# A change to a kernel

A Trainium2 kernel in raw Bass. Each change is traced through the code before it is run; then its result is given, and at the end why.

## The inputs

From the reference program:

~~~python
D_MODEL = 1024
BATCH = 1
SEQ = 512
DEPTH = 1
N_MIXERS = 2
N_HYENA_LAYERS = (DEPTH + N_MIXERS - 1) // N_MIXERS
N_NA_LAYERS = DEPTH // N_MIXERS
GRID_W = 64
RMS_EPS = 1e-6
HY_SHORT_CONV = 3
HY_EMB_DIM = 33
HY_N_BANDS = (HY_EMB_DIM - 1) // 2
HY_FILTER_WIDTH = 64
HY_FAST_DECAY_PCT = 0.3
HY_SLOW_DECAY_PCT = 1.5
HY_DECAY_TARGET = 1e-2
NA_HEADS = 16
NA_HEAD_DIM = D_MODEL // NA_HEADS
NA_KH = 8
NA_KW = 16
FFN_HIDDEN = -(-8 * D_MODEL // (3 * 256)) * 256
DEPTH_2 = 2
CHUNK = 64
N_MEM = 256
A_GROUPS = 4
A_GROUP_DIM = 128
A_WIDTH = A_GROUPS * A_GROUP_DIM
A_BLOCK = 128
FOX_HEADS = 8
FOX_HEAD_DIM = 64
FOX_WIDTH = FOX_HEADS * FOX_HEAD_DIM
Q_BLOCK = 128
POOL_WINDOWS = (2, 4, 8, 16)
POOL_GROUP_DIM = 128
POOL_WIDTH = len(POOL_WINDOWS) * POOL_GROUP_DIM
CONV_WIDTH = 512
CONV_K = 3
MIX_WIDTH = 1024
EVEN_IN = 2 * A_WIDTH + 3 * FOX_WIDTH + FOX_HEADS
ODD_IN = POOL_WIDTH + 3 * CONV_WIDTH
XA_HEADS = 4
XA_HEAD_DIM = 128
XA_WIDTH = XA_HEADS * XA_HEAD_DIM
def setup_inputs(seed=0):
    out = dict(first_inputs(seed))
    for name, value in second_inputs(seed + 1).items():
        if name != "x":
            out[name + "_2"] = value
    return out
def setup_inputs(seed=0):
    import zlib
    import numpy as np
    out = dict(_drawn_inputs(seed))
    spreads = {}
    factors = {'norm_ffn': 2.74,
     'hy_f_b1': 8.0,
     'hy_f_b2': 8.0,
     'hy_f_b3': 8.0,
     'hy_f_freq': 8.0,
     'g_xa_2': 8.0,
     'g_mem_2': 5.503,
     'xa_gq_2': 8.0,
     'xa_gk_2': 8.0,
     'e_g_qn_2': 6.017,
     'e_g_kn_2': 5.236,
     'o_s_pool_2': 2.932}
    for name, (base, spread) in spreads.items():
        noise = np.random.default_rng([zlib.crc32(name.encode()), seed]).standard_normal(out[name].shape)
        drawn = base * np.exp(spread * noise) if base else spread * noise
        out[name] = __import__('jax').numpy.asarray(drawn.astype(out[name].dtype))
    for name, factor in factors.items():
        out[name] = (out[name] * factor).astype(out[name].dtype)
    return out
~~~

## The kernel

This version passes the check below. Parts that the changes do not touch are left out, as marked.

~~~python
import math
from contextlib import ExitStack, contextmanager
import numpy as np
import concourse.bass as bass
from concourse import mybir
P = 128
T = 512
D = 1024
KT = D // P
TT = T // P
FF = -(-(8 * D) // (3 * 256)) * 256
FT = FF // P
M = 256
BLK = 2048
HALF_BLK = BLK // 2
BLK_HALVES = (slice(0, HALF_BLK), slice(HALF_BLK, BLK))
EPS = 1e-6
NEG = -1e30
HEADS, HD = 8, 64
XH, XD = 4, 128
CH = 64
MIXED_AT = 58 * 1024
# ... lines 23 to 25 left out
HALF = D // 2
# ... lines 27 to 31 left out
def param_columns():
    col, at = {}, 0
# ... lines 34 to 69 left out
TAPS_AFTER = {2: (0, 0), 3: (0, 1), 4: (0, 2), 5: (0, 3), 7: (1, 0), 8: (1, 1), 9: (1, 2), 10: (1, 3)}
PAIRS = HEADS // 2
def fox_steps():
    order = [("S", 0, qt) for qt in range(TT)]
    for p in range(PAIRS):
        for qt in range(TT):
# ... lines 76 to 82 stand in the diff
    order, waiting = [], []
    def scores(p, qt):
        order.append(("S", p, qt))
        order.extend(waiting)
        waiting[:] = [("R", p, qt)]
    for qt in range(TT):
        scores(0, qt)
    for p in range(PAIRS):
        for qt in range(TT):
            if p + 1 < PAIRS:
                scores(p + 1, qt)
# ... lines 94 to 100 stand in the diff
class Count:
    def __init__(self, sem, step=1):
        self.sem, self.step, self.n, self.i, self.per = sem, step, 0, None, 0
    def value(self, back=0):
        v = self.step * (self.n - back)
        return v if self.i is None else self.i * (self.step * self.per) + v
    def next(self, k=1):
        self.n += k
        return self.value()
# ... lines 110 to 119 left out
def build(nc, ins, out):
    F32, F32R, I32 = mybir.dt.float32, mybir.dt.float32r, mybir.dt.int32
    ALU = mybir.AluOpType
    ACT = mybir.ActivationFunctionType
    AX = mybir.AxisListType
# ... lines 125 to 127 left out
    def at(name, shape, dtype=F32, offset=None):
# ... lines 129 to 143 left out
    w_raw = [at(f"w_raw{s}", [P, BLK]) for s in range(2)]
    w_hi = [at(f"w_hi{s}", [P, BLK], F32R) for s in range(2)]
    w_lo = [at(f"w_lo{s}", [P, BLK], F32R) for s in range(2)]
    a_at = base[0]
    a_hi = at("a_hi", [P, KT, T], F32R)
    a_lo = at("a_lo", [P, KT, T], F32R)
    tmp_at = base[0]
    tmp = [at(f"tmp{i}", [P, T]) for i in range(5)]
# ... lines 152 to 160 left out
    def par(name, k=0, rows=P):
# ... lines 162 to 170 left out
    put, _ = area()
# ... lines 172 to 182 left out
    e_hi = put("e_hi", [P, TT, HALF], F32R)
    e_lo = put("e_lo", [P, TT, HALF], F32R)
    o_hi = put("o_hi", [P, TT, HALF], F32R)
    o_lo = put("o_lo", [P, TT, HALF], F32R)
    zpad_at = pos[0]
    s_hi = put("s_hi", [P, TT, HALF], F32R)
    s_lo = put("s_lo", [P, TT, HALF], F32R)
# ... lines 190 to 193 left out
    late_h, _ = area(h3_at)
    odd_part = late_h("odd_part", [P, 2, HALF])
    prod = late_h("prod", [P, 2, HALF])
    g_pm = at("g_pm", [P, 2, 2, 2, HALF], offset=tmp_at)
    padded, _ = area(tmp_at)
    zbuf = [padded(f"zpad{j}", [P, T + 2]) for j in range(2)]
    tap_abs = tmp[3:5]
    net, _ = area(zpad_at)
# ... lines 202 to 210 left out
    s_hi = [s_hi, at("s_hi1", [P, TT, HALF], F32R, offset=x_at)]
    s_lo = [s_lo, at("s_lo1", [P, TT, HALF], F32R, offset=x_at + 4 * TT * HALF)]
    x_again = at("x_again", [P, TT, D], offset=zpad_at)
    y_hi, y_lo, y_raw = [], [], []
    e_hi, e_lo, o_hi, o_lo = [[first, at(f"{name}1", [P, TT, HALF], F32R, offset=a_at + 4 * TT * HALF * i)]
                              for i, (name, first) in enumerate((("e_hi", e_hi), ("e_lo", e_lo), ("o_hi", o_hi), ("o_lo", o_lo)))]
    for half, start in enumerate((eo_at, a_at)):
# ... lines 218 to 221 left out
    put, _ = area()
# ... lines 223 to 225 left out
    u_t = put("u_t", [P, 4, T])
    g_tok = put("g_tok", [P, TT, T])
    late, _ = area()
# ... lines 229 to 235 left out
    late, _ = area(v_at)
    q_raw = late("q_raw", [P, TT, T])
# ... lines 238 to 240 left out
    row_small = put("row_small", [P, P])
# ... lines 242 to 245 left out
    late, _ = area(pos[0] + 8192)
    w_sp = late("w_sp", [P, 4, P])
    bs_bc = late("bs_bc", [P, 4, P])
    gate, gate_log = late("gate", [8, T]), late("gate_log", [8, T])
    late, _ = area(pos[0] + 16384 + 8192)
    k_raw = late("k_raw", [P, TT, T])
    ye_hi = put("ye_hi", [P, KT, T], F32R)
    ye_lo = put("ye_lo", [P, KT, T], F32R)
    late, _ = area(tmp_at)
# ... lines 255 to 259 left out
    late, _ = area(a_at)
    pt_hi = [[late(f"pt_hi{i}{b}", [P, 2, 2 + 2 * i, 2 * P], F32R) for b in range(2 - i)] for i in range(2)]
    pt_lo = [[late(f"pt_lo{i}{b}", [P, 2, 2 + 2 * i, 2 * P], F32R) for b in range(2 - i)] for i in range(2)]
    def turned(pt, p, qt, j=None):
# ... lines 264 to 288 left out
    late_x, _ = area(mem_at)
    xo_hi = late_x("xo_hi", [P, XH, T], F32R)
    xo_lo = late_x("xo_lo", [P, XH, T], F32R)
    put, _ = area()
# ... lines 293 to 297 left out
    put, _ = area(region + MIXED_AT)
# ... lines 299 to 301 left out
    acc = ctx.enter_context(nc.psum_tensor("acc", [P, 4, 512], F32))
    aux = ctx.enter_context(nc.psum_tensor("aux", [P, 4, 512], F32))
    def sem(name):
        return ctx.enter_context(nc.semaphore(name))
    raw_ready = [sem(f"raw_ready{s}") for s in range(2)]
    raw_clear = sem("raw_clear")
    w_hi_ready = sem("w_hi_ready")
    w_lo_ready = sem("w_lo_ready")
    w_passed = sem("w_passed")
    acc_ready = sem("acc_ready")
    acc_free = sem("acc_free")
    aux_ready = sem("aux_ready")
    aux_free = sem("aux_free")
    act_input = sem("act_input")
    act_result = sem("act_result")
# ... lines 317 to 332 left out
    in_ident, in_const, in_filter = sem("in_ident"), sem("in_const"), sem("in_filter")
    in_gain, in_param = sem("in_gain"), sem("in_param")
    in_half = [sem(f"in_half{h}") for h in range(2)]
# ... lines 336 to 342 stand in the diff
    assert DOWN[-1][1] == FT
    FOX_BLOCK = 18 + FT + 12 + 11 + 2
    CROSS_BLOCKS = [FOX_BLOCK + 2, FOX_BLOCK + 2 + 8 + FT + 12 + 8 + 4]
    n_blocks = [0]
    block_outs = []
    mark, acc_mark = {}, {}
# ... lines 349 to 375 left out
    def _(pe):
        lo_seen, acc_freed, aux_freed = Count(w_lo_ready), Count(acc_free), Count(aux_free)
        inputs, squares, scaled = Count(pe_input), Count(sq_ready), Count(probs_scaled)
        n_acc, n_aux, scores = [0], [0], [0]
# ... lines 380 to 383 left out
        def open_acc(name=None):
            acc_mark[name] = n_acc[0]
            if n_acc[0] >= 4:
                pe.wait_ge(acc_free, acc_freed.next())
            n_acc[0] += 1
            return acc[:, (n_acc[0] - 1) % 4, :]
        def open_aux(name=None):
            if n_aux[0] >= 4:
                pe.wait_ge(aux_free, aux_freed.next())
            mark[name] = n_aux[0]
            n_aux[0] += 1
            return aux[:, (n_aux[0] - 1) % 4, :]
        def aux_result(name):
            pe.wait_ge(aux_free, mark[name] + 1)
        def operand(k=1):
            pe.wait_ge(pe_input, inputs.next(k))
        def second_half():
            pe.wait_ge(w_lo_ready, lo_seen.next())
        def block_in(k, width, whole=False):
            pe.wait_ge(w_lo_ready, lo_seen.next(2 if whole else 1))
            s = len(block_outs) % 2
            return [w[s][:, 0:k * width].rearrange("p (k c) -> p k c", k=k) for w in (w_hi, w_lo)]
        def exact(o, l_hi, l_lo, r_hi, r_lo, start, stop):
            nc.tensor.matmul(o, l_hi, r_hi, start=start, stop=False)
            nc.tensor.matmul(o, l_hi, r_lo, start=False, stop=False)
            return nc.tensor.matmul(o, l_lo, r_hi, start=False, stop=stop)
        def acc_result(name):
            pe.wait_ge(acc_free, acc_mark[name] + 1)
        def wide_block(r_hi, r_lo, kt=KT, outs=2, between=None, wait_from=KT, n=T, rows=P, name=None,
                       inside=None, each=None, low_from=KT):
            wh, wl = block_in(kt, rows * outs, whole=kt * rows * outs <= HALF_BLK)
            for o in range(outs):
                bank = open_acc((name, o))
                for k in range(kt):
# ... lines 418 to 427 left out
                    cs = slice(o * rows, (o + 1) * rows)
                    last = exact(bank[0:rows, 0:n], wh[:, k, cs], wl[:, k, cs], r_hi[:, k, 0:n], r_lo[:, k, 0:n],
                                 k == 0, k == kt - 1)
                last.then_inc(acc_ready, 1)
# ... lines 432 to 443 stand in the diff
                    for k in range(4):
                        if t == 0 and k == 2:
                            second_half()
                        ts = slice(t * P, (t + 1) * P)
                        last = exact(banks[t], l_hi[:, 4 * b + k, ts], l_lo[:, 4 * b + k, ts], wh[:, k, :], wl[:, k, :],
                                     b == 0 and k == 0, b == 1 and k == 3)
                    if b == 1:
                        last.then_inc(acc_ready, 1)
                if b == 0:
                    last.then_inc(w_passed, 1)
                block_done(tiles if b else 0)
                if between and b == 0:
                    between()
        def stats(sums=sumsq, wait=True):
            if wait:
                pe.wait_ge(acc_free, n_acc[0] - 2)
            bank = open_aux("stats")
            nc.tensor.matmul(bank, ones[:, :], sums[:, :], start=True, stop=True).then_inc(aux_ready, 1)
        def stats_columns(*sums):
# ... lines 463 to 467 left out
            last.then_inc(aux_ready, 1)
        def transposes(name, parts, in_acc=False):
# ... lines 470 to 473 left out
            last.then_inc(acc_ready if in_acc else aux_ready, 1)
        def plain(name, l, r, rows=P, n=T):
            bank = open_aux(name)
            nc.tensor.matmul(bank[0:rows, 0:n], l, r, start=True, stop=True).then_inc(aux_ready, 1)
        def out_projection(r_hi, r_lo, ready=0, after_first=None, low_from=KT):
# ... lines 479 to 506 left out
        def taps(half, n):
# ... lines 508 to 511 left out
            for r in range(2):
# ... lines 513 to 516 left out
                nc.tensor.matmul(bank, h3[:, n * P:(n + 1) * P], f_wout[:, r, :], start=True, stop=True)\
                    .then_inc(aux_ready, 3 if last_taps and r else 1)
# ... lines 519 to 522 left out
        for b in range(12):
            between = {0: x_stats, 1: lambda: layer(1)}.get(b)
            each = (lambda k: x_transposes(k + 3) if k + 3 < KT else None) if b == 0 else None
            if b - 1 in TAPS_AFTER:
                between = lambda b=b: taps(*TAPS_AFTER[b - 1])
            wide_block(a_hi, a_lo, between=between, wait_from=0 if b == 0 else KT, each=each)
            if b == 2:
                layer(2)
        def signal(half, in_acc):
            for t in range(TT):
                par, j = t // 2, t % 2
                transposes(("s", half, t), [s_t[:, 4 * half + ct, 256 * j:256 * (j + 1)]
                                            .rearrange("c (n two) -> c two n", two=2)[:, par, :] for ct in range(4)],
                           in_acc=in_acc)
        def tap_norms():
            pe.wait_ge(tap_sum, 2 * TT)
            for j in range(3):
                open_aux(("no norm", j))
            bank = open_aux("norms")
            for h, sums in enumerate((sumsq, sq)):
                for ct in range(4):
# ... lines 544 to 565 stand in the diff
                pe.wait_ge(y_lo_ready, 2 * (2 * half + j + 1))
                for ct in range(4):
                    cs = slice(ct * P, (ct + 1) * P)
                    for odd in range(2):
                        ns = slice(256 * odd, 256 * (odd + 1))
                        for t in (j, 2 + j):
                            last = exact(banks[ct][:, ns], y_hi[half][:, 4 * odd + t, cs], y_lo[half][:, 4 * odd + t, cs],
                                         inv_hi[:, t, ns], inv_lo[:, t, ns], t == 0 and not odd, t == 3 and odd == 1)
                    if j == 1:
                        last.then_inc(acc_ready if in_acc else aux_ready, 1)
        pe.wait_ge(acc_free, 12)
# ... lines 577 to 583 stand in the diff
        forward("S", 0, 0, False, middle=lambda: signal(1, True))
        forward("G", 0, 1, True)
        forward("S", 0, 1, True)
        pe.wait_ge(eo_ready, 3 * TT)
        pe.wait_ge(late_eo_ready, TT)
        forward("G", 1, 0, False)
# ... lines 590 to 603 left out
        def out_transposes(k, first):
            pe.wait_ge(acc_free, first + k + 1)
            transposes(("out", k), [x[:, k, t * P:(t + 1) * P] for t in range(TT)])
        def swiglu(last=False):
            wide_block(a_hi, a_lo, inside=stats, wait_from=0)
# ... lines 609 to 615 left out
            for pair in range(4):
                banks = []
                for k0, k1 in DOWN:
                    wh, wl = block_in(k1 - k0, 256)
                    for o in range(2):
                        if k0 == 0:
                            banks.append(open_acc())
                        cs = slice(o * P, (o + 1) * P)
# ... lines 624 to 644 left out
        def even_sums():
            pe.wait_ge(acc_free, n_acc[0] - 2)
            stats_columns(sumsq, tmp[4])
        def even_roots():
            operand()
            for first in (40, 44):
# ... lines 651 to 654 left out
                last.then_inc(aux_ready, 1)
        def gmlp(g):
# ... lines 657 to 660 left out
            last.then_inc(aux_ready, 1)
        def gmlps():
            operand()
            pe.wait_ge(g_scaled, TT)
            for g in range(4):
                gmlp(g)
        wide_block(a_hi, a_lo, inside=even_sums, wait_from=0)
        wide_block(a_hi, a_lo, between=even_roots)
        pe.wait_ge(in_even, 16 * 4)
        transposes("w_sp", [w_sp[:, g, :] for g in range(4)])
        token_blocks(a_hi, a_lo, TT, name="g")
        wh, wl = block_in(KT, 8, whole=True)
        bank = open_acc("f")
        open_acc("f spare")
        for k in range(KT):
# ... lines 676 to 699 stand in the diff
                    for j in range(2):
                        cs = slice(HD * j, HD * j + P)
                        last = exact(bank[:, out_cs], v_hi[:, kt, p, cs], v_lo[:, kt, p, cs], hi[:, j, kt, qs], lo[:, j, kt, qs],
                                     kt == 0 and j == 0, kt == kts - 1 and j == 1)
            last.then_inc(aux_ready, 1)
        for what, p, qt in FOX_PE:
            n = P * (qt + 1)
            if what == "S":
# ... lines 708 to 719 left out
                for j in range(2):
                    nc.tensor.matmul(banks[j][:, n - 2 * P:n], ident_r[:, :], mask_r if qt else mask_0,
                                     start=False, stop=True)                        .then_inc(acc_ready, 1)
            elif what == "T":
                pe.wait_ge(probs_scaled, scaled.next(2))
                tiles = [[prob_e[j][qt][:, kt * P:(kt + 1) * P] for kt in range(qt + 1)] for j in range(2)]
                if qt < 2:
                    transposes(("T", p, qt, 0), tiles[0] + tiles[1])
                else:
                    for j in range(2):
                        transposes(("T", p, qt, j), tiles[j])
# ... lines 731 to 733 left out
        banks = [open_acc(("mixed", o)) for o in range(2)]
        for o in range(2):
            cs = slice(o * P, (o + 1) * P)
# ... lines 737 to 745 left out
        for o in range(2):
            cs, k = slice(o * P, (o + 1) * P), KT - 1
# ... lines 748 to 750 left out
        for _ in range(3):
# ... lines 752 to 852 left out
        wide_block(a_hi, a_lo, inside=stats, wait_from=0)
# ... lines 854 to 867 left out
        swiglu(last=True)
    @block.vector
    def _(dve):
        V = nc.vector
        acc_done, acc_read = Count(acc_ready), Count(acc_free)
        aux_done, aux_read = Count(aux_ready), Count(aux_free)
        to_act, from_act, to_pe, steps = Count(act_input), Count(act_result), Count(pe_input), Count(dve_step)
        n_acc, n_aux = [0], [0]
# ... lines 876 to 885 left out
        def step(ins):
            signal_with(ins, steps)
            settle()
        def for_act(ins):
            signal_with(ins, to_act)
        def for_pe(ins):
            signal_with(ins, to_pe)
        def acted(k=1):
            dve.wait_ge(act_result, from_act.next(k))
# ... lines 895 to 899 left out
        def free_acc(ins, again=False):
            signal_with(ins, acc_read)
            if again:
                settle()
# ... lines 904 to 908 left out
        def free_aux(ins, again=False):
            signal_with(ins, aux_read)
            if again:
                settle()
# ... lines 913 to 927 left out
        def root(dst, src, n, scratch, psum=True, last=step, eps=EPS):
            for j, ins in enumerate(inverse_root(dst, src, n, scratch, psum, eps)):
                (last if j == 2 else step)(ins)
# ... lines 931 to 933 left out
        def halve(hi, lo, src, last=for_pe):
            last(V.tensor_tensor(lo, src, hi.bitcast(F32), ALU.subtract))
# ... lines 936 to 946 left out
        def add_square(k, sums, square, last=None):
# ... lines 948 to 952 left out
        def residual(next_gain, after_second=None):
            add = lambda k, bank: V.tensor_tensor(x[:, k, :], x[:, k, :], bank, ALU.add)
            normed_sum(add, next_gain, after_second)
        def normed_sum(add, next_gain, after_second=None):
# ... lines 957 to 1061 left out
        def signal_sums(in_acc, last=for_act):
# ... lines 1063 to 1072 left out
        def products(half, f, in_acc, inside=None):
# ... lines 1074 to 1123 left out
        signal_sums(True, last=step)
# ... lines 1125 to 1176 left out
        for j, ins in enumerate(newton(small[:, 40:48], small[:, 60:68], small[:, 68:76])):
# ... lines 1178 to 1190 left out
        for t in range(TT):
            acted()
            step(V.tensor_reduce(row_small[:, 4 * t:4 * t + 4], tmp[t][:, :].rearrange("p (g c) -> p g c", g=4),
                                 axis=AX.X, op=ALU.add))
# ... lines 1195 to 1198 left out
        dve.wait_ge(acc_free, acc_read.value())
        take_acc()
        f_bank = acc[:, (n_acc[0] - 1) % 4, :]
        take_acc()
        ins = V.tensor_tensor(gate[:, :], f_bank[0:8, :], rstd[0:8, :], ALU.mult)
        ins.then_inc(acc_free, 2)
        acc_read.next(2)
        newest[0] = acc_read
# ... lines 1207 to 1214 stand in the diff
            step(V.tensor_scalar(decay_r[0:8, :], f1, -1.0, None, ALU.mult))
            for r in (32, 96):
                step(V.scalar_tensor_tensor(decay_r[r:r + 8, :], f1, -1.0, decay_r[0:8, :].bitcast(F32), ALU.mult, ALU.subtract))
            for_pe(V.tensor_scalar(decay_r[64:72, :], f1, -1.0, None, ALU.mult))
        def spatial_gate(g):
# ... lines 1220 to 1251 stand in the diff
                acted()
                free_aux(V.scalar_tensor_tensor(lo[:, i, :], bank, gain, hi[:, i, :].bitcast(F32), ALU.mult, ALU.subtract))
# ... lines 1254 to 1268 stand in the diff
        normalized_heads(k_raw, 0, 2)
        normalized_heads(k_raw, 2, 4)
        heads_low(k_hi, k_lo, par("e_g_kn_2"))
        for t in range(TT):
            bank = take_acc()
            acted()
# ... lines 1275 to 1278 left out
        def next_aux():
            dve.wait_ge(aux_ready, aux_done.next())
# ... lines 1281 to 1283 left out
        for what, p, qt in FOX_DVE + [("O", PAIRS - 1, 0)]:
            n = P * (qt + 1)
            if what == "S":
                dve.wait_ge(acc_ready, acc_done.next(2))
# ... lines 1288 to 1292 left out
            elif what == "R":
                dve.wait_ge(acc_free, exp_done[p, qt])
# ... lines 1295 to 1320 left out
        def cross(layer):
# ... lines 1322 to 1332 left out
            for m in range(2):
                scale = small[:, 32 + 4 * m:36 + 4 * m].rearrange("p (h one) -> p h one", one=1).to_broadcast([P, XH, P])
# ... lines 1335 to 1348 left out
            def columns(first):
                bank = take_aux()
                eps, cs = small[:, 72:76], slice(4 * first, 4 * first + 8)
# ... lines 1352 to 1496 left out
    def _(act):
        S = nc.scalar
        evac, results, steps, inputs = Count(acc_free), Count(act_result), Count(act_step), Count(act_input)
        outs_done, passed = Count(acc_ready), Count(w_passed)
        raw = [Count(r, 16) for r in raw_ready]
        n_split = [0]
        def split_next():
            b = n_split[0]
            if b >= len(block_outs):
                return
            act.wait_ge(raw_ready[b % 2], raw[b % 2].next())
            if b >= 2:
                outs = block_outs[b - 2]
                if outs:
                    act.wait_ge(acc_ready, outs_done.next(outs))
                else:
                    act.wait_ge(w_passed, passed.next())
            for half in BLK_HALVES:
                S.activation(w_hi[b % 2][:, half], w_raw[b % 2][:, half], ACT.Copy).then_inc(w_hi_ready, 1)
            n_split[0] += 1
        def result(ins):
            ins.then_inc(act_result, 1)
        def step(ins):
            ins.then_inc(act_step, 1)
            act.wait_ge(act_step, steps.next())
        def given(k=1):
            act.wait_ge(act_input, inputs.next(k))
# ... lines 1524 to 1546 left out
        for k in range(KT):
# ... lines 1548 to 1550 left out
            act.wait_ge(aux_ready, n + 1)
            if k >= 2:
                act.wait_ge(aux_free, n - 1)
            S.activation(tmp[k % 2][:, :], aux[:, n % 4, :], ACT.Square)
            if k == 0:
                act.wait_ge(aux_free, n)
# ... lines 1557 to 1566 left out
        def even_odd_hi(half, n):
            S.activation(e_hi[half][:, n, :], eo[:, 0, n, :], ACT.Copy)
            S.activation(o_hi[half][:, n, :], eo[:, 1, n, :], ACT.Copy).then_inc(eo_hi_ready, 1)
        def tap_halves(half, n):
# ... lines 1571 to 1575 left out
            S.activation(tap_abs[1][:, :], aux[:, last % 4, :], ACT.Abs)                .then_inc(aux_free, 4 if (half, n) == (1, TT - 1) else 2)
            if half == 0:
                even_odd_hi(0, n)
            if (half, n) == (0, TT - 1):
                half_inputs(act, 1)
        for b in range(12):
# ... lines 1582 to 1588 stand in the diff
                    if b - 1 in TAPS_AFTER:
                        tap_halves(*TAPS_AFTER[b - 1])
                row = part * KT + 2 * j + e
                act.wait_ge(z_ready, 2 * b + e + 1)
# ... lines 1593 to 1599 stand in the diff
        def banks_of(name):
            if name in acc_mark:
                act.wait_ge(acc_ready, acc_mark[name] + 1)
                return acc
            act.wait_ge(aux_ready, mark[name] + 1)
            return aux
        def freed(name):
            if name in acc_mark:
                act.wait_ge(acc_free, acc_mark[name] + 1)
            else:
                act.wait_ge(aux_free, mark[name] + 1)
        def signal(half):
# ... lines 1612 to 1615 left out
            result(S.activation(s_hi[half][:, :, :], banks[:, :, :], ACT.Copy))
        def skips(half):
            for ct in range(4):
# ... lines 1619 to 1631 stand in the diff
                if odd:
                    freed(("S", half, f, 3))
                ts = slice(4 * odd + f, 4 * odd + 4, 2)
                S.activation(y_hi[half][:, ts, :], y_raw[half][:, ts, :], ACT.Copy).then_inc(y_hi_ready, 1)
        def gated_high(half, ct):
# ... lines 1637 to 1639 left out
            result(ins_) if half == 0 else ins_.then_inc(c_hi_ready, 1)
# ... lines 1641 to 1643 left out
        odd_copy("G", 0, 0)
        even_odd_hi(1, 2)
        even_odd_hi(1, 3)
        skips(0)
        freed(("G", 0, 0, 3))
        signal(1)
# ... lines 1650 to 1658 stand in the diff
        odd_copy("S", 1, 0)
        spectrum_high(0, 1)
        filter_copy(1, 1, True)
        act.wait_ge(g_summed, 3)
        odd_copy("S", 1, 1)
        for k in range(KT):
            n = mark[("x again", k)]
            act.wait_ge(aux_ready, n + 1)
            S.activation(x[:, k, :], aux[:, n % 4, :], ACT.Copy).then_inc(aux_free, 1)
# ... lines 1668 to 1670 left out
        for half in range(2):
# ... lines 1672 to 1717 left out
        for i, scale in ((0, 0.0), (1, 1.0), (2, 0.0)):
# ... lines 1719 to 1722 left out
        for t in range(TT):
# ... lines 1724 to 1726 left out
            act.wait_ge(acc_ready, n + 1)
            S.activation(g_tok[:, t, :], acc[:, n % 4, :], ACT.Gelu_apprx_tanh, scale=small[:, 40 + t:41 + t]).then_inc(acc_free, 1)
            act.wait_ge(acc_free, n + 1)
# ... lines 1730 to 1732 left out
        for t in range(TT):
            for g in range(4):
                v = g_tok[:, t, g * P:(g + 1) * P]
                ins_ = S.activation(v, v, ACT.Copy, scale=row_small[:, 16 + 4 * t + g:17 + 4 * t + g])
            ins_.then_inc(g_scaled, 1)
        split_next()
        given()
        evac.next(2)
        step(S.activation(tmp[4][0:8, :], gate[:, :], ACT.Abs))
# ... lines 1742 to 1756 stand in the diff
                act.wait_ge(aux_ready, n + 1)
                result(S.activation(hi[:, i, :], aux[:, n % 4, :], ACT.Copy, scale=gain))
        spatial_high(0)
        spatial_high(1)
        split_next()
        raw_squares("q", q_raw, 0, 2)
        spatial_high(2)
# ... lines 1764 to 1771 stand in the diff
        heads_high("k", k_hi, par("e_g_kn_2"))
        split_next()
        for t in range(TT):
            n = acc_mark[("v", t)]
            act.wait_ge(acc_ready, n + 1)
            for j in range(2):
# ... lines 1778 to 1785 stand in the diff
                given()
                for j in range(2):
                    evac.next()
                    i = 2 * qt + j
# ... lines 1790 to 1795 stand in the diff
                    act.wait_ge(aux_ready, m + 1)
                    result(S.activation(turned(pt_hi, p, qt, j), from_bank(aux[:, m % 4, :], qt), ACT.Copy))
            else:
                m = mark[("O", p)]
                act.wait_ge(aux_ready, m + 1)
# ... lines 1801 to 1803 left out
        def memory(layer):
# ... lines 1805 to 1809 left out
            for j in range(4):
                n = mark[("mem", layer, j)]
                act.wait_ge(aux_ready, n + 1)
                for e in range(2):
                    k = 2 * j + e
                    ins_ = S.activation(m_hi[:, k, :], aux[:, n % 4, e * M:(e + 1) * M], ACT.Copy,
                                        scale=par("g_mem_2", 8 * layer + k))
# ... lines 1817 to 1819 left out
        def cross(layer):
            def acc_bank(name):
                n = acc_mark[name]
                act.wait_ge(acc_ready, n + 1)
                return acc[:, n % 4, :]
            def aux_bank(name):
                n = mark[name]
                act.wait_ge(aux_ready, n + 1)
# ... lines 1828 to 1832 left out
            def exponentials(h, parts=(0, 1)):
                for j in parts:
# ... lines 1835 to 1837 left out
                    if h >= 2:
                        for e in range(2):
                            c, m = 4 * h + 2 * j + e, 2 * i + e
                            shifted = S.activation(small[:, 88 + m:89 + m], small[:, 128 + m:129 + m], ACT.Copy,
                                                   scale=small[:, 96 + c:97 + c])
                        step(shifted)
                    for e in range(2):
                        c, s = 4 * h + 2 * j + e, 8 + 4 * (h % 3) + 2 * j + e
                        ins_ = S.activation(xp[h % 3][:, 2 * j + e, :], bank[:, e * M:(e + 1) * M], ACT.Exp,
                                            scale=small[:, 96 + c:97 + c], bias=small[:, 88 + 2 * i + e:89 + 2 * i + e],
# ... lines 1848 to 1862 left out
            for m in range(2):
                bank = aux_bank(("key", layer, m))
                result(S.activation(xk_hi[:, :, m * P:(m + 1) * P], bank.rearrange("p (h c) -> p h c", h=XH), ACT.Copy,
                                    scale=small[:, 1:2]))
# ... lines 1867 to 1875 left out
            for m in range(2):
                act.wait_ge(values_ready, 2 * layer + m + 1)
                result(S.activation(xv_hi[:, m, :], aux[:, mark[("value", layer, m)] % 4, :], ACT.Copy,
                                    scale=small[:, 20 + m:21 + m]))
# ... lines 1880 to 1896 left out
        for j in range(2):
# ... lines 1898 to 1900 left out
            if j == 0:
                for g in range(4):
                    n = mark[("pool", g)]
                    act.wait_ge(aux_ready, n + 1)
# ... lines 1905 to 1915 left out
        swiglu(lambda k: evacuated())
    @block.gpsimd
    def _(pool):
# ... lines 1919 to 1929 stand in the diff
            if n == 0:
                nc.gpsimd.tensor_tensor(sums[:, :], tap_abs[0][:, :], tap_abs[1][:, :], ALU.add).then_inc(tap_sum, 1)
            else:
# ... lines 1933 to 1950 left out
        def spectrum_low(half, f):
            for odd in range(2):
                ts = slice(4 * odd + f, 4 * odd + 4, 2)
                pool.wait_ge(y_hi_ready, y_seen.next())
                nc.gpsimd.tensor_tensor(y_lo[half][:, ts, :], y_raw[half][:, ts, :], y_hi[half][:, ts, :].bitcast(F32),
                                        ALU.subtract).then_inc(y_lo_ready, 1)
        def filter_sums(half, f, freed, marks):
            pool.wait_ge(freed, marks[("G", half, f, 3)] + 1)
# ... lines 1959 to 1972 left out
        for ct in range(4):
            k = 4 + ct
            pool.wait_ge(c_hi_ready, ct + 1)
            nc.gpsimd.tensor_tensor(c_lo[:, k, :], s_t[:, k, :], c_hi[:, k, :].bitcast(F32), ALU.subtract).then_inc(c_lo_ready, 1)
        lo_half(1)
        def lo_blocks(first, end):
            if first % 2:
                lo_half(1)
                first += 1
            if end - first > 1:
                with counted_loop(pool, (end - first) // 2, {hi_seen: 4}):
                    for s in range(2):
                        lo_half(s)
            if end > first and end % 2:
                lo_half(0)
        def scale_heads(h):
            pool.wait_ge(sums_inverted, inverted.next())
            i = 76 + 4 * (h % 3)
# ... lines 1991 to 1997 stand in the diff
                pool.wait_ge(sums_inverted, inverted.next())
# ... lines 1999 to 2004 stand in the diff
            scale_heads(0)
            lo_blocks(block + 5, block + 6)
            scale_heads(1)
            lo_blocks(block + 6, block + 7)
# ... lines 2009 to 2013 left out
    def _(sp):
        lo_seen = Count(w_lo_ready)
        def load(src, k):
            s = n_blocks[0] % 2
            if n_blocks[0] >= 2:
                sp.wait_ge(w_lo_ready, lo_seen.next(2))
# ... lines 2020 to 2101 left out
    arrays, ins = {}, {}
    given = {n: _np.ascontiguousarray(a) for n, a in inputs.items() if not n.startswith("na_")}
    for name, a in {**given, **shape_constants()}.items():
        arrays[f"in_{name}"] = a
        ins[name] = nc.dram_tensor(f"in_{name}", a.shape, _mybir.dt.from_np(a.dtype), kind="ExternalInput").ap()
# ... lines 2107 to 2110 left out
~~~

## The check

Each version is built for the chip and then run in the instruction-level simulator with its race detector on. The run must end, and the outputs must be finite and agree with the reference within bounds. A version can fail by a data race, a semaphore race, a deadlock, NaN or inf, wrong values, a read of memory that it has not written, or a refusal by the build. The simulator fills memory that was never written with NaN and refuses most reads of bytes that still belong to an earlier tile.

## Change 1, to the kernel above

~~~diff
--- before.py
+++ after.py
@@ -76,7 +76,7 @@
             order.append(("T", p, qt))
             if p + 1 < PAIRS:
                 order.append(("S", p + 1, qt))
-            if p and qt == 1:
+            if p and qt == 0:
                 order.append(("O", p - 1, 0))
     return order
 def fox_vector_steps():
@@ -94,7 +94,7 @@
             elif waiting:
                 order.append(waiting.pop())
             order.append(("T", p, qt))
-            if p and qt == 1:
+            if p and qt == 0:
                 order.append(("O", p - 1, 0))
     return order
 FOX_PE, FOX_DVE = fox_steps(), fox_vector_steps()
@@ -336,7 +336,7 @@
     in_even, in_pool = sem("in_even"), sem("in_pool")
     in_x_again = sem("in_x_again")
     in_mem = [sem(f"in_mem{n}") for n in range(2)]
-    g_scaled, raw_scaled = sem("g_scaled"), sem("raw_scaled")
+    g_scaled = sem("g_scaled")
     sums_inverted, probs_scaled = sem("sums_inverted"), sem("probs_scaled")
     values_ready = sem("values_ready")
     DOWN = [(0, 8), (8, 15), (15, 22)]
@@ -432,12 +432,12 @@
                 if between and o == 0:
                     between()
             block_done(outs)
-        def token_blocks(l_hi, l_lo, tiles, name=None, between=None, inside=None):
+        def token_blocks(l_hi, l_lo, tiles, name=None, between=None, inside=None, at=None):
             banks = []
             for b in range(2):
                 wh, wl = block_in(4, 512)
                 for t in range(tiles):
-                    if inside and (b, t) == (0, 2):
+                    if (b, t) == at:
                         inside()
                     if b == 0:
                         banks.append(open_acc((name, t)))
@@ -544,22 +544,23 @@
                     last = nc.tensor.matmul(bank[:, 4 * h + ct:4 * h + ct + 1], sums[:, ct * P:(ct + 1) * P], ones[:, 0:1],
                                             start=True, stop=True)
             last.then_inc(aux_ready, 4)
-        def forward(what, half, f, in_acc, middle=None):
-            for par in range(2):
-                if par and middle:
+        def forward(what, half, f, in_acc, odd_first=True, middle=None):
+            banks = acc if in_acc else aux
+            for i in range(4):
+                par, trig = (1 - i // 2 if odd_first else i // 2), i % 2
+                if i == 2 and middle:
                     middle()
-                for trig in range(2):
-                    name = (what, half, f, 2 * par + trig)
-                    if what == "G":
-                        r_hi, r_lo = [tile[half] for tile in ((e_hi, e_lo), (o_hi, o_lo))[trig]]
-                    else:
-                        r_hi, r_lo = s_hi[half], s_lo[half]
-                    bank = open_acc(name) if in_acc else open_aux(name)
-                    cs = slice(256 * trig + P * f, 256 * trig + P * (f + 1))
-                    for n in (2 * par, 2 * par + 1):
-                        last = exact(bank, fwd_hi[:, n, cs], fwd_lo[:, n, cs], r_hi[:, n, :], r_lo[:, n, :],
-                                     n == 2 * par, n == 2 * par + 1)
-                    last.then_inc(acc_ready if in_acc else aux_ready, 1)
+                name = (what, half, f, i)
+                if what == "G":
+                    r_hi, r_lo = [tile[half] for tile in ((e_hi, e_lo), (o_hi, o_lo))[trig]]
+                else:
+                    r_hi, r_lo = s_hi[half], s_lo[half]
+                open_acc(name) if in_acc else open_aux(name)
+                cs = slice(256 * trig + P * f, 256 * trig + P * (f + 1))
+                for n in (2 * par, 2 * par + 1):
+                    last = exact(banks[:, 2 * par + trig, :], fwd_hi[:, n, cs], fwd_lo[:, n, cs], r_hi[:, n, :], r_lo[:, n, :],
+                                 n == 2 * par, n == 2 * par + 1)
+                last.then_inc(acc_ready if in_acc else aux_ready, 1)
         def inverse(half, in_acc):
             banks = [open_acc(("y", half, ct)) if in_acc else open_aux(("y", half, ct)) for ct in range(4)]
             for j in range(2):
@@ -577,7 +578,7 @@
         signal(0, False)
         fwd_hi, fwd_lo = block_in(TT, 512, whole=True)
         pe.wait_ge(eo_ready, 2 * TT)
-        forward("G", 0, 0, True)
+        forward("G", 0, 0, True, odd_first=False)
         tap_norms()
         aux_result(("s", 0, TT - 1))
         pe.wait_ge(acc_free, 24)
@@ -676,24 +677,26 @@
             last = exact(bank[0:8, :], wh[:, k, :], wl[:, k, :], a_hi[:, k, :], a_lo[:, k, :], k == 0, k == KT - 1)
         last.then_inc(acc_ready, 2)
         block_done(2)
-        token_blocks(a_hi, a_lo, TT, name="q", inside=gmlps)
+        token_blocks(a_hi, a_lo, TT, name="q", inside=gmlps, at=(0, 3))
         def head_transposes(name, raw):
-            pe.wait_ge(raw_scaled, 1 if name == "q" else 2)
+            acc_result((name, TT - 1))
             for i in range(PAIRS):
                 transposes((name, i), [raw[:, t, i * P:(i + 1) * P] for t in range(TT)])
-        token_blocks(a_hi, a_lo, TT, name="k", between=lambda: head_transposes("q", q_raw))
+        token_blocks(a_hi, a_lo, TT, name="k", inside=lambda: head_transposes("q", q_raw), at=(1, 1))
         token_blocks(a_hi, a_lo, TT, name="v", between=lambda: head_transposes("k", k_raw))
         operand()
         aux_result(("k", PAIRS - 1))
         assert n_acc[0] % 2 == 0
         def mixed_values(p):
-            aux_result(("T", p, TT - 1, 1))
+            aux_result(("T", p, 1, 0))
             if p == 0:
                 acc_result(("v", TT - 1))
             bank = open_aux(("O", p))
             for i in range(2):
                 hi, lo = [pt[i][p % len(pt[i])] for pt in (pt_hi, pt_lo)]
                 kts = 2 + 2 * i
+                if i == 1:
+                    aux_result(("T", p, TT - 1, 1))
                 for kt in range(kts):
                     qs = slice(P if kt == kts - 1 else 0, 2 * P)
                     out_cs = slice(2 * P * i + qs.start, 2 * P * (i + 1))
@@ -1207,8 +1210,8 @@
         settle()
         for_act(V.tensor_scalar(gate[:, :], gate[:, :], small[0:8, 0:1], None, ALU.add))
         step(V.memset(decay_r[:, :].bitcast(F32), 0.0))
-        def decays():
-            acted()
+        def decays(logs):
+            dve.wait_ge(act_result, logs)
             f1 = tmp[4][0:8, :]
             step(V.scalar_tensor_tensor(gate[:, :], gate[:, :], 0.0, gate_log[:, :], ALU.min, ALU.subtract))
             step(V.tensor_tensor_scan(f1, ones[0:8, 0:1].to_broadcast([8, T]), gate[:, :], 0.0, ALU.mult, ALU.add))
@@ -1220,32 +1223,39 @@
             bank = take_aux()
             step(V.scalar_tensor_tensor(bank.rearrange("p (n t) -> p n t", n=TT), bank.rearrange("p (n t) -> p n t", n=TT),
                                         par("e_g_v_2", g), bs_bc[:, g:g + 1, :].to_broadcast([P, TT, P]), ALU.mult, ALU.add))
-            free_aux(V.tensor_tensor(u_t[:, g, :], bank, u_t[:, g, :], ALU.mult), again=True)
+            for_act(V.tensor_tensor(bank, bank, u_t[:, g, :], ALU.mult))
+            spatial_banks.append(bank)
+        spatial_banks = []
         def spatial_low(g):
             acted()
-            halve(ye_hi[:, g, :], ye_lo[:, g, :], u_t[:, g, :], last=step)
+            halve(ye_hi[:, g, :], ye_lo[:, g, :], spatial_banks[g], last=free_aux)
         def by_head(ap):
             return ap.rearrange("p (h d) -> p h d", h=HEADS)
-        scaled = Count(raw_scaled)
         def normalized_heads(raw, first, end):
-            scr = [row_small[:, 32 * i:32 * (i + 1)] for i in range(4)]
-            row_sums, mult, half, square = scr
+            acted(end - first)
+            bank = acc[:, (n_acc[0] + end - first - 1) % 4, :]
+            row_sums, half, t_, mult = [bank[:, 16 * i:16 * (i + 1)] for i in range(4)]
+            y = row_small[:, 0:16]
             for t in range(first, end):
-                acted()
-                step(V.tensor_reduce(row_sums[:, 8 * t:8 * t + 8], by_head(tmp[t][:, :]), axis=AX.X, op=ALU.add))
-            cs = slice(8 * first, 8 * end)
-            by_time = row_sums[:, cs].rearrange("p (t h) -> p t h", h=HEADS)
+                ins = V.tensor_reduce(row_sums[:, 8 * (t - first):8 * (t - first + 1)], by_head(tmp[t][:, :]), axis=AX.X, op=ALU.add)
+            free_acc(ins, again=True)
+            by_time = row_sums.rearrange("p (t h) -> p t h", h=HEADS)
             step(V.scalar_tensor_tensor(by_time, by_time, 1.0 / HD,
                                         eps_of[:, first:end].rearrange("p (t one) -> p t one", one=1)
                                         .to_broadcast([P, end - first, HEADS]), ALU.mult, ALU.add))
-            root(mult[:, cs], row_sums[:, cs], 1, (half[:, cs], square[:, cs]), psum=False, eps=0.0)
+            step(V.tensor_scalar(half, row_sums, 0.5, None, ALU.mult))
+            step(V.tensor_scalar(y.bitcast(I32), half.bitcast(I32), -0.5, float(0x5F3759DF - (1 << 22) - (1 << 31)),
+                                 ALU.mult, ALU.add))
+            for n_step in range(3):
+                step(V.tensor_tensor(t_, half, y, ALU.mult))
+                step(V.tensor_tensor(t_, t_, y, ALU.mult))
+                step(V.scalar_tensor_tensor(mult if n_step == 2 else y, t_, 1.5, y, ALU.subtract, ALU.mult))
             n_acc[0] += end - first
             acc_done.next(end - first)
-            dve.wait_ge(acc_free, acc_read.next(end - first))
             for t in range(first, end):
-                scale = mult[:, 8 * t:8 * t + 8].rearrange("p (h one) -> p h one", one=1).to_broadcast([P, HEADS, HD])
+                scale = mult[:, 8 * (t - first):8 * (t - first + 1)].rearrange("p (h one) -> p h one", one=1).to_broadcast([P, HEADS, HD])
                 ins = V.tensor_tensor(by_head(raw[:, t, :]), by_head(raw[:, t, :]), scale, ALU.mult)
-            (signal_with if end == TT else lambda ins, _: step(ins))(ins, scaled)
+            free_acc(ins, again=True)
         def heads_low(hi, lo, gain):
             for i in range(PAIRS):
                 bank = take_aux()
@@ -1254,15 +1264,16 @@
         step(V.tensor_scalar(small[:, 1:2], par("e_g_qn_2"), HD ** -0.5, None, ALU.mult))
         spatial_gate(0)
         spatial_gate(1)
-        decays()
+        logs = from_act.next()
         spatial_low(0)
         spatial_low(1)
         spatial_gate(2)
+        spatial_gate(3)
         normalized_heads(q_raw, 0, 2)
         spatial_low(2)
         normalized_heads(q_raw, 2, 4)
-        spatial_gate(3)
         spatial_low(3)
+        decays(logs)
         heads_low(q_hi, q_lo, small[:, 1:2])
         for t in (v_hi, v_lo):
             step(V.memset(t[:, :, :, HD:2 * HD].bitcast(F32), 0.0))
@@ -1582,7 +1593,7 @@
             j, part = b // 3, b % 3
             for e in range(2):
                 if e:
-                    if b == 0:
+                    if b <= 2:
                         split_next()
                     if b in (1, 2):
                         sine(b)
@@ -1593,7 +1604,7 @@
                 evac.next()
                 result(S.activation(acc[:, (2 * b + e) % 4, :], zbuf[e][:, 0:T], ACT.Identity,
                                     bias=small[:, 104 + row:105 + row], scale=par("hy_conv_w", row)))
-            if b:
+            if b > 2:
                 split_next()
             if b in TAPS_AFTER:
                 windows(*TAPS_AFTER[b])
@@ -1619,13 +1630,14 @@
                 k = 4 * half + ct
                 S.activation(s_t[:, k, :], s_t[:, k, :], ACT.Copy, scale=par("hy_skip", k))
         def odd_copy(what, half, f):
-            banks = banks_of((what, half, f, 3))
+            banks = banks_of((what, half, f, 1 if what == "S" else 3))
             result(S.activation(odd_part[:, :, :], banks[:, 2:4, :], ACT.Copy))
         def filter_copy(half, f, in_acc):
             given()
+            banks, set_free = banks_of(("G", half, f, 1)), acc_free if in_acc else aux_free
+            S.activation(odd_part[:, :, :], banks[:, 2:4, :], ACT.Copy).then_inc(set_free, 2)
             banks = banks_of(("G", half, f, 3))
-            S.activation(g_pm[:, f, 0, :, :], banks[:, 0:2, :], ACT.Copy)
-            S.activation(odd_part[:, :, :], banks[:, 2:4, :], ACT.Copy).then_inc(acc_free if in_acc else aux_free, 4)
+            S.activation(g_pm[:, f, 0, :, :], banks[:, 0:2, :], ACT.Copy).then_inc(set_free, 2)
         def spectrum_high(half, f):
             given()
             for odd in range(2):
@@ -1650,9 +1662,9 @@
         odd_copy("S", 0, 0)
         filter_copy(0, 1, True)
         skips(1)
-        spectrum_high(0, 0)
         act.wait_ge(g_summed, 1)
         odd_copy("S", 0, 1)
+        spectrum_high(0, 0)
         act.dma_start(x_again[:, :, :], ins["x"][0].rearrange("(t p) d -> p t d", p=P)).then_inc(in_x_again, 16)
         filter_copy(1, 0, False)
         act.wait_ge(g_summed, 2)
@@ -1742,15 +1754,14 @@
         step(S.activation(gate_log[:, :], tmp[4][0:8, :], ACT.Exp, scale=-1.0))
         result(S.activation(gate_log[:, :], gate_log[:, :], ACT.Ln, bias=1.0))
         def spatial_high(g):
-            act.wait_ge(aux_free, mark[("gmlp", g)] + 1)
-            result(S.activation(ye_hi[:, g, :], u_t[:, g, :], ACT.Copy))
+            given()
+            result(S.activation(ye_hi[:, g, :], aux[:, mark[("gmlp", g)] % 4, :], ACT.Copy))
         def raw_squares(name, raw, first, end):
             for t in range(first, end):
                 n = acc_mark[(name, t)]
                 act.wait_ge(acc_ready, n + 1)
+                S.activation(raw[:, t, :], acc[:, n % 4, :], ACT.Copy)
                 result(S.activation(tmp[t][:, :], acc[:, n % 4, :], ACT.Square))
-                act.wait_ge(acc_free, n)
-                S.activation(raw[:, t, :], acc[:, n % 4, :], ACT.Copy).then_inc(acc_free, 1)
         def heads_high(name, hi, gain):
             for i in range(PAIRS):
                 n = mark[(name, i)]
@@ -1764,8 +1775,8 @@
         raw_squares("q", q_raw, 2, 4)
         split_next()
         spatial_high(3)
+        split_next()
         heads_high("q", q_hi, small[:, 1:2])
-        split_next()
         raw_squares("k", k_raw, 0, 4)
         evac.next(2 * TT)
         split_next()
@@ -1778,8 +1789,9 @@
                 ins_ = S.activation(one_of_pair(v_hi, t, j), by_pair(acc[:, n % 4, :])[:, :, j, :], ACT.Copy,
                                     scale=small[:, 40 + t:41 + t])
             result(ins_)
+            if t == 2:
+                S.activation(gate_log[:, 0:1], gate_log[:, 1:2], ACT.Exp)
         evac.next(TT)
-        split_next()
         for what, p, qt in FOX_PE + [("O", PAIRS - 1, 0)]:
             n = P * (qt + 1)
             if what == "S":
@@ -1790,6 +1802,8 @@
                     bank = acc[:, acc_mark[("S", p, qt, j)] % 4, 0:n]
                     S.activation(prob_e[j][qt][:, :], bank, ACT.Exp, bias=small[:, 8 + i:9 + i],
                                  accum_out=small[:, 16 + i:17 + i]).then_inc(acc_free, 1)
+                if (p, qt) == (2, 0):
+                    split_next()
             elif what == "T":
                 for j in range(1 if qt < 2 else 2):
                     m = mark[("T", p, qt, j)]
@@ -1919,11 +1933,13 @@
         for s in range(2):
             nc.gpsimd.memset(w_raw[s][:, :], 0.0).then_inc(raw_clear, 1)
         hi_seen = Count(w_hi_ready)
+        def lo_part(s, half):
+            pool.wait_ge(w_hi_ready, hi_seen.next())
+            nc.gpsimd.tensor_tensor(w_lo[s][:, half], w_raw[s][:, half], w_hi[s][:, half].bitcast(F32), ALU.subtract)\
+                .then_inc(w_lo_ready, 1)
         def lo_half(s):
             for half in BLK_HALVES:
-                pool.wait_ge(w_hi_ready, hi_seen.next())
-                nc.gpsimd.tensor_tensor(w_lo[s][:, half], w_raw[s][:, half], w_hi[s][:, half].bitcast(F32), ALU.subtract)\
-                    .then_inc(w_lo_ready, 1)
+                lo_part(s, half)
         def add_taps(half, n):
             pool.wait_ge(aux_free, mark[("taps", half, n, 1)] + 1)
             sums = (sumsq, sq)[half]
@@ -1991,7 +2007,7 @@
             nc.gpsimd.tensor_tensor(xp[h % 3][:, :, :], xp[h % 3][:, :, :],
                                     small[:, i:i + 4].rearrange("p (e one) -> p e one", one=1).to_broadcast([P, TT, M]),
                                     ALU.mult).then_inc(probs_scaled, 1)
-        lo_blocks(16, FOX_BLOCK)
+        lo_blocks(16, FOX_BLOCK - 1)
         inverted = Count(sums_inverted)
         for p in range(PAIRS):
             for qt in range(TT):
@@ -1999,6 +2015,8 @@
                 for j in range(2):
                     e, i = prob_e[j][qt], 2 * qt + j
                     nc.gpsimd.tensor_scalar(e[:, :], e[:, :], small[:, 24 + i:25 + i], None, ALU.mult).then_inc(probs_scaled, 1)
+                if (p, qt) in ((2, 0), (3, 0)):
+                    lo_part((FOX_BLOCK - 1) % 2, BLK_HALVES[p - 2])
         first = FOX_BLOCK
         for block in CROSS_BLOCKS:
             lo_blocks(first, block + 5)
~~~

### Trace

1. Hunks in order.
- `fox_steps` and `fox_vector_steps`: the O step moves from after T(p,1) to after T(p,0).
- The semaphore `raw_scaled` goes.
- `token_blocks` gets `at`.
- `forward` takes the odd pair first and writes fixed banks `2 * par + trig`. G(0,0) keeps even first.
- `gmlps` moves to (0,3), and the q transposes move to (1,1) of k. `head_transposes` waits on `acc_free`.
- `mixed_values` waits in two stages.
- `decays(logs)` runs later.
- `spatial_gate` leaves its product in the aux bank, and `spatial_low` frees it.
- `normalized_heads` keeps its scratch in an acc bank.
- `split_next` moves for b = 1 and 2 and around FOX.
- `odd_copy("S")` waits on index 1. `filter_copy` frees 2 + 2. `spectrum_high(0, 0)` moves behind `odd_copy("S", 0, 1)`.
- `spatial_high` reads aux, and `raw_squares` no longer frees.
- A dummy Exp is added. The Pool's last FOX block is split into two `lo_part` calls.

2. FOX order. For p=1 the order is T(1,0), S(2,0), O(0). `mixed_values(0)` reads pt_hi[0][0] and pt_hi[1][0]. pt_hi[1] has `2 - i` = 1 buffer, and T(1,2), which rewrites it, comes later than O(0) in the list. Does PE read before ACT writes? The two waits `aux_result(("T", p, 1, 0))` and `aux_result(("T", p, TT - 1, 1))` cover the operands. The `TT - 1` wait precedes the i == 1 reads. T(0,3) is already listed before O(0). This closes. The DVE list has the same edit.

3. `normalized_heads(q_raw, 0, 2)`: `acted(2)` follows two Squares. On ACT's queue the raw Copy stands ahead of each Square, and `result` hangs on the Square. ACT is strict FIFO, so the copy precedes it. The scratch is in the pair's last bank. The first `free_acc` adds 1, which releases only the pair's first bank, and the second adds 1 after the last scale. PE cannot open the scratch bank before that.
Operands: `V.tensor_tensor(t_, half, y)` has one PSUM input, because `y` is in row_small. `t_, t_, y` and the last `scalar_tensor_tensor` have one each. The Trainium skill's PSUM page allows one PSUM tensor input, so this is legal. The first reduce has no settle before the second, but they write disjoint columns.

4. ACT and DVE counts in the gate region. ACT results run: logs, high 0, high 1, q squares 0-1, high 2, q squares 2-3, high 3. DVE takes logs (`from_act.next()`), low 0, low 1, `acted(2)`, low 2, `acted(2)`, low 3. They agree. `spatial_high` takes one `given()` per gate, and gates 0 to 3 each send one `for_act`. `halve(..., spatial_banks[g], last=free_aux)` has one PSUM input, and ACT's read of the bank comes before it through `acted()`. `tmp[4]` is written by `decays` after the ACT Exp that read it, since `logs` follows that Exp. Closed.

5. Pool blocks. FOX_BLOCK = 18+22+12+11+2 = 65. `lo_blocks(16, 64)` runs 24 pairs. Block 64 has slot 0 and `(FOX_BLOCK - 1) % 2` = 0. Its halves come after (2,0) and (3,0). ACT splits it at S(2,0), before the Pool needs `w_hi_ready`. PE reads it after FOX. No cycle is seen.

6. `forward` banks. Odd first gives i=0→bank 2, 1→3, 2→0, 3→1. `open_acc` still waits by opening number. Behind another odd-first forward the numbers map to the same banks. Behind signal(1), opened in order 0 to 3, G(0,1) i=0 waits only for s(1,0)'s free while it writes bank 2. Safety needs the four to be freed together, and the lines that free them are left out. This stays open and is not counted.

7. `filter_copy` reads banks 2:4 after index 1, which is banks 2 and 3 by step 6. It then reads 0:2 after index 3. Both G(0,1) and the later ones are odd first. G(0,0) uses `odd_copy("G", 0, 0)`, which still waits on 3. The banks are right.

8. `odd_copy("S", 0, 1)` now waits for S(0,1) index 1 rather than 3. Its own data, banks 2 and 3, are complete then. What else leaned on the stronger wait? ACT's queue after the change reads:
`act.wait_ge(g_summed, 1)`, `odd_copy("S", 0, 1)`, `spectrum_high(0, 0)`, `act.dma_start(x_again[:, :, :], ...)`.
`x_again = at("x_again", [P, TT, D], offset=zpad_at)` takes 4·1024·4 = 16384 bytes per partition at zpad_at. `zpad_at = pos[0]` stands directly before `s_hi = put("s_hi", ...)` and `s_lo = put(...)`, at 8192 bytes each. The DMA therefore overwrites exactly s_hi[0] and s_lo[0].

9. Who still reads them? `forward("S", 0, 1, True)` uses `r_hi, r_lo = s_hi[half], s_lo[half]` with half 0. At i=0,1 par=1 reads n=2,3. At i=2,3 par=0 reads n=0,1. Index 1's `acc_ready` fires after i=1 while the twelve matmuls of i=2 and i=3 are still to come. Those read s_hi[0][:, 0:2, :] and s_lo[0][:, 0:2, :].

10. Does `spectrum_high(0, 0)`, now in between, order the DMA? It waits `given()`, and `freed(("S", 0, 0, 3))`, which is an aux count of S(0,0). Its activations write y_hi[0] from y_raw[0]. In the old order this `given()` came before `odd_copy("S", 0, 1)`, so its DVE signal cannot depend on that copy. By its data it marks y of frequency half 0. The DVE body is left out, but nothing printed ties it to S(0,1) index 3. `g_summed` 1 concerns G(0,1), which PE issued before S(0,1). PE itself waits for nothing of ACT that would bring i=3 ahead of the DMA. The old wait on index 3 was the only printed edge, and the change removed it.

11. Remaining places. Moving `spectrum_high(0, 0)` keeps the order of the `given()` calls, and it has no `result`. `odd_part` is released through `g_summed` 1. The dummy Exp reads gate_log, which ACT wrote, and nothing printed afterwards needs that column beyond decays. `decays` reads gate_log on DVE before k's heads, and ACT reaches v after those results. The early `split_next` at b <= 2 waits on its own acc counts and shows no cycle.

12. Weighing. One fault is found. The x_again DMA writes s_hi[0] and s_lo[0] with no order against PE's S(0,1) matmuls of index 2 and 3. Missing order is present on every schedule, and a race detector reports it whether or not the bytes arrive late. Step 6 is a lesser possible fault. The forecast is a data race. The doubt is an unseen DVE signal that could cover PE's last reads.

Verdict before the run: it fails with a data race (chance of passing: 17 in 100).

### Result

The version deadlocked.

~~~text
DeadlockException: Deadlock detected!
simulate(): machine quiescent with 63 timeline(s) still parked — deadlock:
  core 0 I-10182: parked on SemWait { wait: SyncWait { sync_type: semaphore, id: 106, ant_name: Some("acc_ready"), wait_mode: sem_ge_imm, wait_value: Some(136), wait_reg: None }, receive_overhead_ns: 8 }
  core 0 I-1060: parked on SemWait { wait: SyncWait { sync_type: semaphore, id: 107, ant_name: Some("acc_free"), wait_mode: sem_ge_imm, wait_value: Some(33), wait_reg: None }, receive_overhead_ns: 29 }
~~~

## Trying a fix

PE opens S(0,1) as acc number 36 (24 from the twelve blocks, then G(0,0), signal(1), G(0,1)), so it waits for `acc_free` 33. Only `filter_copy(0, 1, True)` gives that, and ACT is stuck before it in `odd_copy("S", 0, 0)`. The changed line asks for ("S", 0, 0, 1). The FOX scores use the same key, with p, qt, j, and overwrite or add it in `acc_mark`. `banks_of` looks there first, so ACT awaits the second FOX score, an odd opening after an even count: `acc_ready` 136 fits 135 + 1. Deadlock. ("S", 0, 1, 1) and the half-1 names collide likewise. A repair needs a key FOX never makes. Since j stops at 1, index 3 is one, and it also restores the order of step 10. A fresh alias for index 1 would leave that race.

~~~diff
--- before.py
+++ after.py
@@ -1631,5 +1631,5 @@
                 S.activation(s_t[:, k, :], s_t[:, k, :], ACT.Copy, scale=par("hy_skip", k))
         def odd_copy(what, half, f):
-            banks = banks_of((what, half, f, 1 if what == "S" else 3))
+            banks = banks_of((what, half, f, 3))
             result(S.activation(odd_part[:, :, :], banks[:, 2:4, :], ACT.Copy))
         def filter_copy(half, f, in_acc):
~~~

All four S copies now find their own marks, so ACT reaches `filter_copy` and PE gets its 33. S(0,1) needs `acc_free` 36 at most, which that copy supplies before the next `odd_copy`. The x_again DMA again follows PE's last reads of s_hi[0]. G keys with index 1 do not collide. Risks remain in the left-out lines that free the banks, in the Pool's order of `filter_sums` and `spectrum_low`, and in the rewritten gate and head code. Chance of passing: 62 in 100.

The patched version passed the check.

The run confirms that `odd_copy`'s key was the fault; the race of steps 8 to 10 never ran as such, and the patched version was not run on a chip. The patch cures the collision by taking back one line, and gives up the S copies' early start on banks 2 and 3. For those banks alone, index 3 is more order than needed. `open_acc` still overwrites a repeated name without a check.

## Why change 1 failed

The rule comes from the code: `open_acc` does `acc_mark[name] = n_acc[0]` with no guard, the last write wins, and PE's whole body, FOX included, fills the dictionary before ACT's waits are built. `if name in acc_mark` then decides the memory as well as the count.

Before the change index 3 protected `odd_copy`, since FOX's j is only 0 or 1. A chip would hang too: the Trainium skill's page on debugging hangs lists unsatisfiable semaphore waits as a cause.

The trace in hindsight. Step 8 went wrong. It read the wait as "S(0,1) index 1 rather than 3" and took the key to resolve to that opening. Step 1 noted the new index, and no step ran the lookup in `banks_of`. The first user, `odd_copy("S", 0, 0)`, was never resolved. The printed `acc_mark[("S", p, qt, j)]`, beside `if name in acc_mark`, showed both the clash and the wrong memory.

Step 12's "present on every schedule" is also false: ACT stops before it issues the `x_again` DMA, so the race cannot come first. As built, the wait of `odd_copy("S", 0, 1)` asks for a later `acc_ready` than index 3 did, so the weaker wait of steps 8 to 10 and the missing order of step 12 hold only for the intended key.

The race was a sound reading of the printed lines for that intended order, masked here and not run. In the patched version index 3 of S(0,1) stands before the DMA again. The Trainium skill's TensorE page says matmuls complete in program order, so that wait covers the last reads of `s_hi[0]` and `s_lo[0]`.

To carry over. When a change makes a wait look up a build-time mark under a new key, or writes a mark under a name that a wait already looks up, list every writer of that key in each dictionary that the lookup tests, later phases included, and resolve the key to one number and one memory before reasoning about the wait.
